# A change to a kernel

A Trainium2 kernel in Tile. Each change is traced through the code before it is run; then its result is given, and at the end why.

## The inputs

From the reference program:

~~~python
D_MODEL = 2048
BATCH = 1
SEQ = 256
DEPTH = 1
GDN_HEADS = D_MODEL // 256
GDN_HEAD_DIM = 128
GDN_WIDTH = GDN_HEADS * GDN_HEAD_DIM
CONV_WIDTH = 4
CHUNK = 64
DSA_HEADS = D_MODEL // 256
DSA_HEAD_DIM = 128
DSA_WIDTH = DSA_HEADS * DSA_HEAD_DIM
IDX_HEADS = D_MODEL // 256
IDX_HEAD_DIM = 64
TOPK_MAX = 256
Q_BLOCK = 128
REL_BUCKETS = 32
REL_MAX_DIST = 128
D_FF = -(-8 * D_MODEL // (3 * 256)) * 256
DEEPNORM_ALPHA = (2 * DEPTH) ** 0.25
DEEPNORM_BETA = (8 * DEPTH) ** -0.25
LN_EPS = 1e-5
RMS_EPS = 1e-6
SPLIT_SIZES = (
    3 * GDN_WIDTH,
    GDN_HEADS,
    GDN_HEADS,
    GDN_WIDTH,
    DSA_WIDTH, DSA_WIDTH, DSA_WIDTH,
    IDX_HEADS * IDX_HEAD_DIM,
    IDX_HEAD_DIM,
    IDX_HEADS,
    D_MODEL,
    D_MODEL,
)
D_IN = sum(SPLIT_SIZES)
kernel_name = 'hybrid_gdn_dsa_deepnorm_block'
_drawn_inputs = setup_inputs
def setup_inputs(seed: int = 0) -> dict:
    key = jax.random.key(seed)
    ks = jax.random.split(key, 16)
    f32 = jnp.float32
    def nrm(k, shape, scale):
        return jax.random.normal(k, shape, f32) * scale
    x = nrm(ks[0], (BATCH, SEQ, D_MODEL), 1.0)
    rel_bias = nrm(ks[1], (REL_BUCKETS, DSA_HEADS), 0.5)
    w_in = nrm(ks[2], (DEPTH, D_MODEL, D_IN), D_MODEL ** -0.5)
    conv_w = nrm(ks[3], (DEPTH, CONV_WIDTH, 3 * GDN_WIDTH), CONV_WIDTH ** -0.5)
    a_log = jnp.log(jax.random.uniform(ks[4], (DEPTH, GDN_HEADS), f32, 1.0, 16.0))
    dt = jnp.exp(jax.random.uniform(ks[5], (DEPTH, GDN_HEADS), f32, math.log(1e-3), math.log(1e-1)))
    dt_bias = dt + jnp.log(-jnp.expm1(-dt))
    gdn_norm_w = 1.0 + nrm(ks[6], (DEPTH, GDN_HEAD_DIM), 0.02)
    w_branch_a = nrm(ks[7], (DEPTH, GDN_WIDTH, D_MODEL), GDN_WIDTH ** -0.5)
    w_branch_b = nrm(ks[8], (DEPTH, DSA_WIDTH, D_MODEL), DSA_WIDTH ** -0.5)
    w_out = nrm(ks[9], (DEPTH, D_MODEL, D_MODEL), DEEPNORM_BETA * D_MODEL ** -0.5)
    ln1_g = 1.0 + nrm(ks[10], (DEPTH, D_MODEL), 0.02)
    ln1_b = nrm(ks[11], (DEPTH, D_MODEL), 0.02)
    w_ffn_in = nrm(ks[12], (DEPTH, D_MODEL, 2 * D_FF), D_MODEL ** -0.5)
    w_ffn_out = nrm(ks[13], (DEPTH, D_FF, D_MODEL), DEEPNORM_BETA * D_FF ** -0.5)
    ln2_g = 1.0 + nrm(ks[14], (DEPTH, D_MODEL), 0.02)
    ln2_b = nrm(ks[15], (DEPTH, D_MODEL), 0.02)
    return {'x': x, 'rel_bias': rel_bias, 'w_in': w_in, 'conv_w': conv_w, 'a_log': a_log,
            'dt_bias': dt_bias, 'gdn_norm_w': gdn_norm_w, 'w_branch_a': w_branch_a,
            'w_branch_b': w_branch_b, 'w_out': w_out, 'ln1_g': ln1_g, 'ln1_b': ln1_b,
            'w_ffn_in': w_ffn_in, 'w_ffn_out': w_ffn_out, 'ln2_g': ln2_g, 'ln2_b': ln2_b}
def setup_inputs(seed=0):
    import zlib
    import numpy as np
    out = dict(_drawn_inputs(seed))
    spreads = {}
    factors = {'gdn_norm_w': 23.3,
     'ln1_g': 2.751,
     'ln1_b': 2.789,
     'ln2_g': 21.509,
     'ln2_b': 21.274,
     'rel_bias': 6.121}
    for name, (base, spread) in spreads.items():
        noise = np.random.default_rng([zlib.crc32(name.encode()), seed]).standard_normal(out[name].shape)
        drawn = base * np.exp(spread * noise) if base else spread * noise
        out[name] = __import__('jax').numpy.asarray(drawn.astype(out[name].dtype))
    for name, factor in factors.items():
        out[name] = (out[name] * factor).astype(out[name].dtype)
    return out
~~~

## The kernel

This version passes the check below. Parts that the changes do not touch are left out, as marked.

~~~python
import math
from contextlib import ExitStack
import concourse.bass as bass
import concourse.tile as tile
from concourse import mybir
from concourse._compat import with_exitstack
F32 = mybir.dt.float32
F32R = mybir.dt.float32r
U32 = mybir.dt.uint32
AF = mybir.ActivationFunctionType
OP = mybir.AluOpType
AX = mybir.AxisListType
PSUM = bass.MemoryType.PSUM
DRAM = bass.MemoryType.DRAM
P = 128
S = 256
D = 2048
KT = D // P
H = 8
NTB = S // P
D_FF = 5632
FT = D_FF // P
ALPHA = 2.0 ** 0.25
LN_EPS = 1e-5
RMS_EPS = 1e-6
HD_SCALE = 128 ** -0.5
BIG = 1e30
TAKEN = -3e38
TOPK = 64
LEAD = 70
LN1_AHEAD = ((20, 20, 20), (38, 32, 22))
X1T_WAIT = (4, 5)
INV_WAIT = 6
VT_WAIT = 6
N_WARM = 9
C_ID, C_TRI, C_ONE, C_M1, C_M2, C_M3, C_LV, C_SH = 0, 128, 256, 384, 512, 640, 768, 960
C_N = 1088
@with_exitstack
def block_kernel(ctx: ExitStack, tc: tile.TileContext, xT, x, cpack, onehot, relb, convw, alog, dtb, gnw,
                 ws, wws, win, wba, wbb, wo, wfi, wfg, wfo, ln1g, ln1b, ln2g, ln2b, out):
    nc = tc.nc
    cst = ctx.enter_context(tc.tile_pool(name="cst", bufs=1, side="left"))
    wp = ctx.enter_context(tc.tile_pool(name="wp", bufs=4, side="left"))
    sm = ctx.enter_context(tc.tile_pool(name="sm", bufs=1, side="left"))
    acc = ctx.enter_context(tc.tile_pool(name="acc", bufs=4, space=PSUM))
    aux = ctx.enter_context(tc.tile_pool(name="aux", bufs=4, space=PSUM))
    dr = ctx.enter_context(tc.tile_pool(name="dr", bufs=1, space=DRAM))
    def ps_aux():
        return aux.tile([P, 512], F32, name="aux", tag="aux")
    def ps_acc():
        return acc.tile([P, 512], F32, name="acc", tag="acc")
    ident = cst.tile([P, P], F32, name="ident")
    ctx.enter_context(tc.manual_schedule(engines={mybir.EngineType.PE, mybir.EngineType.SP}))
    def chunk(src, pool=None, lead=LEAD):
        n = src.shape[1]
        pool = pool or wp
        with tc.high_priority(offset=lead):
            raw = wp.tile([P, n], F32, name="raw", tag="raw")
            nc.sync.dma_start(raw, src)
            hi = pool.tile([P, n], F32R, name="hi", tag="hi")
            nc.scalar.copy(hi, raw)
            lo = pool.tile([P, n], F32R, name="lo", tag="lo")
            nc.vector.tensor_sub(lo, raw, hi.bitcast(F32))
        return hi, lo
    chains = []
    done = {}
    clock = [0]
    def start(gen):
        chains.append([gen, clock[0]])
    def tick():
        clock[0] += 1
        for ch in list(chains):
            wait = ch[1]
            if isinstance(wait, str):
                if wait not in done or done[wait] >= clock[0]:
                    continue
            elif wait > clock[0]:
                continue
            try:
                n = next(ch[0])
            except StopIteration:
                chains.remove(ch)
                continue
            ch[1] = n if isinstance(n, str) else clock[0] + n
    def event(name):
        done[name] = clock[0]
    def finish():
        while chains:
            tick()
    def ws_mm(pss, hi, lo, k0, kn, rh, rl, ncol):
        per = hi.shape[1] // (ncol * P)
        hv = hi.rearrange("p (k c) -> p k c", k=per)
        lv = lo.rearrange("p (k c) -> p k c", k=per)
        for kk in range(per):
            k = k0 + kk
            for c in range(ncol):
                o = pss[c // 2][:, (c % 2) * S:(c % 2 + 1) * S]
                wh = hv[:, kk, c * P:(c + 1) * P]
                wl = lv[:, kk, c * P:(c + 1) * P]
                nc.tensor.matmul(o, wh, rh[:, k, :], start=(k == 0 and c % 2 == 0), stop=False,
                                 skip_group_check=True)
                nc.tensor.matmul(o, wh, rl[:, k, :], start=False, stop=False, skip_group_check=True)
                nc.tensor.matmul(o, wl, rh[:, k, :], start=False, stop=(k == kn - 1),
                                 skip_group_check=True)
    def group_ws(srcs):
        pss = [ps_acc(), ps_acc()]
        for ci, src in enumerate(srcs):
            hi, lo = chunk(src)
            hv = hi.rearrange("p (k c) -> p k c", k=4)
            lv = lo.rearrange("p (k c) -> p k c", k=4)
            for kk in range(4):
                k = 4 * ci + kk
                cs = [slice(c * P, (c + 1) * P) for c in range(2)]
                for c in range(2):
                    nc.tensor.matmul(pss[c], hv[:, kk, cs[c]], X2[k // 4][:, k % 4], start=(k == 0), stop=False,
                                     skip_group_check=True)
                for c in range(2):
                    nc.tensor.matmul(pss[c][:, :S], lv[:, kk, cs[c]], xh[:, k, :], start=False, stop=(k == KT - 1),
                                     skip_group_check=True)
            tick()
        return pss
    def join(dst, ps):
        t = p1.tile([P, S], F32, name="half2", tag="half2", bufs=2)
        nc.scalar.copy(t, ps[:, S:])
        nc.vector.tensor_add(dst, ps[:, :S], t)
    def xs_mm(ps, hi, lo, ci, n, lh, ll, tb):
        hv = hi.rearrange("p (k c) -> p k c", k=2)
        lv = lo.rearrange("p (k c) -> p k c", k=2)
        for kk in range(2):
            k = 2 * ci + kk
            xh = lh[:, k, tb * P:(tb + 1) * P]
            xl = ll[:, k, tb * P:(tb + 1) * P]
            nc.tensor.matmul(ps, xh, hv[:, kk], start=(k == 0), stop=False)
            nc.tensor.matmul(ps, xh, lv[:, kk], start=False, stop=False)
            nc.tensor.matmul(ps, xl, hv[:, kk], start=False, stop=(k == 2 * n - 1))
    def block_xs(srcs, lh, ll):
        pss = [ps_acc(), ps_acc()]
        for ci, src in enumerate(srcs):
            hi, lo = chunk(src)
            for tb in range(NTB):
                xs_mm(pss[tb], hi, lo, ci, len(srcs), lh, ll, tb)
            tick()
        return pss
    def block_xs_stag(srcs, lh, ll, extra, after):
        pss = [ps_acc(), ps_acc()]
        n = len(srcs)
        held = []
        for ci, src in enumerate(srcs):
            hi, lo = chunk(src, extra if n - 8 <= ci < n - 4 else None)
            xs_mm(pss[0], hi, lo, ci, n, lh, ll, 0)
            if ci < n - 8:
                xs_mm(pss[1], hi, lo, ci, n, lh, ll, 1)
            else:
                held.append((ci, hi, lo))
            tick()
        after(0, pss[0])
        for ci, hi, lo in held:
            xs_mm(pss[1], hi, lo, ci, n, lh, ll, 1)
            tick()
        after(1, pss[1])
    def split(hi, lo, src):
        nc.scalar.copy(hi, src)
        nc.vector.tensor_sub(lo, src, hi.bitcast(F32))
    def bc(ap, shape):
        return ap.to_broadcast(shape)
    padp = ctx.enter_context(tc.tile_pool(name="padp", bufs=1, side="right"))
    pad = padp.tile([P, 24], F32, name="pad")
    nc.vector.memset(pad, 0.0)
    pads = sm.tile([P, 16], F32, name="pads")
    nc.vector.memset(pads, 0.0)
    xs_ = ExitStack()
    xpool = xs_.enter_context(tc.tile_pool(name="xp", bufs=1, side="right"))
    X2 = [xpool.tile([P, KT // 4, 2, S], F32R, name=f"X2_{i}") for i in range(4)]
    XH = [t[:, :, 0] for t in X2]
    XL = [t[:, :, 1] for t in X2]
    class KV:
        def __init__(self, tiles):
            self.t = tiles
        def __getitem__(self, idx):
            p, k, r = idx
            return self.t[k // 4][p, k % 4, r]
    xh, xl = KV(XH), KV(XL)
    ph1 = ExitStack()
    p1 = ph1.enter_context(tc.tile_pool(name="p1", bufs=1, side="left"))
    def T(name, shape, dtype=F32):
        return p1.tile(shape, dtype, name=name)
# ... lines 187 to 208 left out
    def C(o, n=P, p=P):
        return cp[:p, o - P:o - P + n]
    def t16(name):
        return T(name, [P, NTB, H])
    bidx = [0]
    def w_in_block():
        b = bidx[0]
        bidx[0] += 1
        return [win[b, i] for i in range(8)]
    gidx = [0]
    def groups(chain, ev, *args):
        for c in (0, 2):
            b = gidx[0]
            gidx[0] += 1
            start(chain(c, group_ws([wws[b, k] for k in range(4)]), ev if c else None, *args))
    def join_chain(c, pss, ev, dst, free=None):
        if free:
            yield free
        for i, ps in enumerate(pss):
            join(dst[:, c + i], ps)
        if ev:
            event(ev)
    def need(*names):
        for n in names:
            assert n in done, n
    xraw = [s_vT, s_rv.rearrange("p a h d -> p (a h) d").rearrange("p (k two) d -> p k (two d)", two=2)]
    wsr = s_mn.rearrange("p a h d -> p (a h d)")
    wsh = oh_.rearrange("p h t -> p (h t)")
    wsl = ol_.rearrange("p h t -> p (h t)")
    warm = sm.tile([P, 1], F32, name="warm")
    nc.vector.memset(warm, 0.0)
    nc.scalar.copy(warm, warm)
    nc.vector.memset(s_bm[:, 0], 0.0)
    a = ps_aux()
    for _ in range(N_WARM):
        nc.tensor.matmul(a[:, :P], s_bm[:, 0, :P], s_bm[:, 0, P:], start=True, stop=True)
    pk = ps_aux()
    pss = [ps_acc(), ps_acc()]
    srcs = w_in_block()
    for i in range(8):
        k0 = 2 * i
        parts = [srcs[i]] if i > 2 else [srcs[i][:, :512], srcs[i][:, 512:]]
        for j, src in enumerate(parts):
            k, n = k0 + j, 2 // len(parts)
            xr = xraw[k // 8][:, k % 8:k % 8 + n, :]
            nc.sync.dma_start(xr, xT[:, k:k + n, :])
            split(XH[k // 4][:, k % 4:k % 4 + n], XL[k // 4][:, k % 4:k % 4 + n], xr)
            hi, lo = chunk(src, lead=0)
            ws_mm(pss, hi, lo, k0 + j, KT, xh, xl, 4)
        if i % 2:
            ww = slice((i - 1) * 256, (i + 1) * 256)
            nc.sync.dma_start(wsr[:, ww], ws[i // 2])
            split(wsh[:, ww], wsl[:, ww], wsr[:, ww])
            ws_mm([pk], wsh[:, ww], wsl[:, ww], k0 - 2, KT, xh, xl, 1)
        if i == 5:
            nc.sync.dma_start(ident, cpack[:, C_ID:C_ID + P])
            nc.sync.dma_start(cp, cpack[:, P:])
            for dst, src in ((cw, convw), (alog_t, alog), (dtb_t, dtb), (oneh[:32, :384], onehot),
                             (oneh[:32, 384:392], relb), (gnw_t, gnw)):
                nc.sync.dma_start(dst, src)
    smT = T("smT", [P, S])
    nc.scalar.copy(smT, pk[:, :S])
    kiT = T("kiT", [P, S])
    smt = T("smt", [P, NTB, 24])
    tab = T("tab", [H, 384])
    d_tab = dr.tile([16, H, 384], F32, name="d_tab")
# ... lines 275 to 277 left out
    half = t16("half")
    nc.gpsimd.memset(half, -0.5)
    def rsqrt(dst, src, n):
        nc.gpsimd.tensor_tensor(dst, src, n, op=OP.pow)
    def taps(y, src, c):
        nc.scalar.activation(y, src, AF.Copy, scale=cw[:, c, 3:4])
        for j in (1, 2, 3):
            nc.vector.scalar_tensor_tensor(y[:, j:], src[:, :S - j], cw[:, c, 3 - j:4 - j], y[:, j:],
                                           op0=OP.mult, op1=OP.add)
    def conv_first(dst, pss):
        for i in range(4):
            taps(dst[:, i, :], pss[i // 2][:, (i % 2) * S:(i % 2 + 1) * S], 8 + i)
        nc.scalar.activation(dst[:, 0:4], dst[:, 0:4], AF.Silu)
    def conv_chain(c, pss, ev, dst, c0):
        pres = []
        for ps in pss:
            pre = p1.tile([P, S], F32, name="pre", tag="pre", bufs=2)
            join(pre, ps)
            pres.append(pre)
        yield 1
        for i, pre in enumerate(pres):
            taps(dst[:, c + i, :], pre, c0 + c + i)
        yield 1
# ... lines 301 to 303 left out
    def v4(a):
        return a.rearrange("p (h j) -> p h j", h=4)
    def quad(fn):
        a = ps_aux()
        for i in range(4):
            fn(a[:, i * P:(i + 1) * P], i)
        return a
    def gates_chain():
        yield 1
        a = ps_aux()
        nc.tensor.matmul(a[:, :S], C(C_SH, P, 64), smT[0:64, :], start=True, stop=True)
        nc.vector.tensor_copy(kiT, a[:, :S])
        a = ps_aux()
        for tb in range(NTB):
            nc.tensor.transpose(a[:, tb * 24:(tb + 1) * 24], smT[64:88, tb * P:(tb + 1) * P], ident[64:88, 64:88])
        nc.vector.tensor_copy(smt.rearrange("p a b -> p (a b)"), a[:, :48])
        a = ps_aux()
        nc.tensor.matmul(a[:H, :384], oneh[:32, 384:392], oneh[:32, :384], start=True, stop=True)
        nc.scalar.copy(tab, a[:H, :384])
# ... lines 323 to 359 left out
        for tb in range(NTB):
# ... lines 361 to 372 left out
    def sumsq_q(h0):
        sq = s_ak.rearrange("p (h t) -> p h t", h=4)
        nc.scalar.activation(sq, s_qT[:, h0:h0 + 4], AF.Square)
        yield 3
        for tb in range(NTB):
            a = quad(lambda o, i: nc.tensor.transpose(o, sq[:, i, tb * P:(tb + 1) * P], ident))
            nc.vector.tensor_reduce(ssq[:, tb, h0:h0 + 4, None], v4(a), axis=AX.X, op=OP.add)
    rk2, rk, nb, nbe, rkb = t16("rk2"), t16("rk"), t16("nb"), t16("nbe"), t16("rkb")
    rq2, rq, fo = t16("rq2"), t16("rq"), t16("fo")
    d_m = dr.tile([4, NTB * H, 32, 32], F32, name="d_m")
    d_x = dr.tile([4, NTB * H, 32, 32], F32, name="d_x")
    def merge(b):
        n = P // (2 * b)
        hi = (64, P) if n == 1 else (0, P)
# ... lines 387 to 437 left out
        for tb in range(NTB):
            for hh in range(2):
                def gram(o, i):
                    kk = s_kT[:, hh * 4 + i, tb * P:(tb + 1) * P]
                    nc.tensor.matmul(o, kk, kk, start=True, stop=True)
# ... lines 443 to 504 left out
        for tb in range(NTB):
# ... lines 506 to 517 left out
    def heads4(fn):
        for hh in range(2):
            a = quad(lambda o, i: fn(o, hh * 4 + i))
            yield v4(a), slice(hh * 4, hh * 4 + 4)
    def mm1(o, l, r):
        nc.tensor.matmul(o, l, r, start=True, stop=True)
    def value_chain():
# ... lines 525 to 534 left out
        for a, hs in heads4(lambda o, h: nc.tensor.transpose(o, s_kT[:, h, 0:P], ident)):
            nc.vector.tensor_mul(kdec[:, hs], a, bc(kd[:, hs, None], [P, 4, P]))
        for a, hs in heads4(lambda o, h: mm1(o, s_u[:, h, :], s_rv[:, 0, h, :])):
            nc.scalar.copy(vn[:, 0, hs], a)
        yield 2
        for a, hs in heads4(lambda o, h: mm1(o, kdec[:, h, :], vn[:, 0, h, :])):
            nc.scalar.copy(st[:, hs], a)
        yield 1
        for a, hs in heads4(lambda o, h: mm1(o, s_in[:, 0, h, :], vn[:, 0, h, :])):
            nc.scalar.copy(so[:, 0, hs], a)
        yield 1
        for a, hs in heads4(lambda o, h: mm1(o, s_kT[:, h, P:], st[:, h, :])):
# ... lines 547 to 551 left out
        for a, hs in heads4(lambda o, h: mm1(o, s_qT[:, h, P:], st[:, h, :])):
            nc.vector.tensor_mul(so[:, 1, hs], a, bc(egc[:, 1, hs, None], [P, 4, P]))
        yield 1
        for a, hs in heads4(lambda o, h: mm1(o, s_u[:, H + h, :], s_rv[:, 1, h, :])):
# ... lines 556 to 558 left out
        for a, hs in heads4(lambda o, h: mm1(o, s_in[:, 1, h, :], vn[:, 1, h, :])):
            nc.vector.tensor_add(so[:, 1, hs], a, so[:, 1, hs])
        for tb in range(NTB):
            sqo = vn[:, tb]
            nc.scalar.activation(sqo, so[:, tb], AF.Square)
            nc.vector.tensor_reduce(fo[:, tb, :, None], sqo, axis=AX.X, op=OP.add)
        nc.vector.scalar_tensor_tensor(fo, fo, 1.0 / P, rq2, op0=OP.mult, op1=OP.mult)
        nc.vector.tensor_scalar(fo, fo, RMS_EPS, None, op0=OP.add)
        rsqrt(fo, fo, half)
        nc.gpsimd.tensor_mul(fo, fo, rq)
        event("o")
    qiT = s_bm[:, 0:4]
    am = {}
    def index_chain():
        yield "qi"
        yield 1
        for tb in range(NTB):
# ... lines 576 to 578 left out
            for g0 in range(0, H, 2 * nh):
                pair = [ps_aux(), ps_aux()]
                for i in range(2 * nh):
                    h = g0 + i
                    hp = slice((h % 2) * 64, (h % 2) * 64 + 64)
                    nc.tensor.matmul(pair[h % 2][:, (i // 2) * ns:(i // 2 + 1) * ns],
                                     qiT[hp, h // 2, tb * P:(tb + 1) * P], kiT[hp, :ns], start=True, stop=True)
                for odd in range(2):
                    rel = p1.tile([P, 512], F32, name="rel", tag="rel", bufs=2)
                    nc.scalar.activation(rel, pair[odd], AF.Relu)
                    for i in range(nh):
# ... lines 590 to 592 left out
                        if h == 0:
                            nc.vector.tensor_scalar(sc, r, wcol, None, op0=OP.mult)
                        else:
                            nc.vector.scalar_tensor_tensor(sc, r, wcol, sc, op0=OP.mult, op1=OP.add)
                yield 2
            nc.vector.tensor_add(sc[:, ns - P:], sc[:, ns - P:], C(C_M3))
# ... lines 599 to 601 left out
            for r in range(TOPK // 8):
                nc.vector.max(m8, cur)
                nc.vector.match_replace(wk, m8, cur, TAKEN)
                cur = wk
            nc.vector.tensor_scalar(wk, wk, 0.5 * TAKEN, -BIG, op0=OP.is_gt, op1=OP.mult)
            nc.vector.tensor_add(wk[:, ns - P:], wk[:, ns - P:], C(C_M3))
            am[tb] = wk
        for b in range(8):
            nc.gpsimd.dma_start(s_bm[b * 16:(b + 1) * 16],
                                bass.AP(tensor=d_tab.tensor, offset=d_tab.offset + 127 - 16 * b,
                                        ap=[[H * 384 - 1, 16], [384, H], [1, S]]))
        event("mask")
# ... lines 614 to 618 left out
    def attend_chain():
        yield "kb"
        yield "mask"
        yield "o"
        yield 1
        for tb in range(NTB):
            ns = P * (tb + 1)
            nh = 512 // ns
            L = lg[tb]
            nc.gpsimd.tensor_tensor(L, s_bm[:, :, S - ns:], bc(am[tb][:, None, :], [P, H, ns]), op=OP.add)
            for g0 in range(0, H, nh):
                a = ps_aux()
                for i in range(nh):
                    h = g0 + i
                    mm1(a[:, i * ns:(i + 1) * ns], qbT[:, h, tb * P:(tb + 1) * P], kbv[:, h, :ns])
                lv = L[:, g0:g0 + nh]
                nc.vector.scalar_tensor_tensor(lv, a.rearrange("p (h t) -> p h t", h=nh), HD_SCALE, lv,
                                               op0=OP.mult, op1=OP.add)
                if g0 + nh == 4:
                    yield 1
            mx = T(f"mx{tb}", [P, H])
            nc.vector.tensor_reduce(mx[:, :, None], L, axis=AX.X, op=OP.max, negate=True)
            sume = T(f"sume{tb}", [P, H])
            for h in range(H):
                nc.scalar.activation(L[:, h], L[:, h], AF.Exp, bias=mx[:, h:h + 1], accum_out=sume[:, h:h + 1])
            nc.vector.reciprocal(sume, sume)
            for h in range(H):
                nc.vector.tensor_scalar(L[:, h], L[:, h], sume[:, h:h + 1], None, op0=OP.mult)
            yield 1
        event("lg")
        yield 4
        for a, hs in heads4(lambda o, h: nc.tensor.transpose(o, lg[0][:, h, :], ident)):
            nc.scalar.copy(pt0[:, hs], a)
        yield 1
        for q in range(4):
            a = quad(lambda o, i: nc.tensor.transpose(o, lg[1][:, q * 2 + i // 2, (i % 2) * P:(i % 2 + 1) * P], ident))
            dst = pt1[:, q * 4:q * 4 + 4].rearrange("p h d -> p (h d)")
            if q % 2:
                nc.vector.tensor_copy(dst, a)
            else:
                nc.scalar.copy(dst, a)
            if q == 1:
                yield 1
        yield "vb"
        yield 2
        for tb in range(NTB):
            for hh in range(2):
                def pv(o, i):
                    h = hh * 4 + i
                    for kb in range(tb + 1):
                        nc.tensor.matmul(o, vb[:, kb, h * P:(h + 1) * P], pt0[:, h] if tb == 0 else pt1[:, h * 2 + kb],
                                         start=(kb == 0), stop=(kb == tb))
                a = quad(pv)
                hs = slice(hh * 4, hh * 4 + 4)
                split(oh_[:, hs, tb * P:(tb + 1) * P], ol_[:, hs, tb * P:(tb + 1) * P], v4(a))
            yield 1
        event("ob")
    zt = s_rv.rearrange("p a h d -> p a (h d)")
    def out_gate_chain():
        yield "z"
        nc.scalar.activation(s_rv, s_rv, AF.Silu)
        nc.gpsimd.tensor_tensor(s_rv.rearrange("p a h d -> p (a h) d"), s_rv.rearrange("p a h d -> p (a h) d"),
                                bc(gnw_t[:, None, :], [P, NTB * H, P]), op=OP.mult)
        for tb in range(NTB):
            for h in range(H):
                nc.vector.scalar_tensor_tensor(so[:, tb, h], so[:, tb, h], fo[:, tb, h:h + 1], s_rv[:, tb, h],
                                               op0=OP.mult, op1=OP.mult)
                if h % 4 == 3:
                    yield 2
        yield "bb"
        yield 2
        for tb in range(NTB):
            for a, hs in heads4(lambda o, h: nc.tensor.transpose(o, so[:, tb, h, :], ident)):
                split(oh_[:, hs, tb * P:(tb + 1) * P], ol_[:, hs, tb * P:(tb + 1) * P], a)
            yield 1
        event("oa")
    for ch in (gates_chain, key_chain, query_chain, value_chain, index_chain, attend_chain, out_gate_chain):
        start(ch())
    conv_first(s_kT, pss)
    event("kc0")
    for dst, h0, c0, ev in ((s_kT, 4, 12, "kc1"), (s_qT, 0, 0, "qc0"), (s_qT, 4, 4, "qc1"),
# ... lines 700 to 702 left out
    def token_block(dst, j, *free):
        pss = block_xs(w_in_block(), xh, xl)
        need(*free)
        for tb, ps in enumerate(pss):
            nc.scalar.copy(dst[:, tb, j * 512:(j + 1) * 512], ps)
    groups(join_chain, None, qbT[:, :4], "vt")
    groups(join_chain, None, qbT[:, 4:])
    groups(join_chain, None, kbv[:, :4], "inv")
    groups(join_chain, "kb", kbv[:, 4:], "inv")
    def gate(dst):
        for j in range(4):
            for tb, ps in enumerate(block_xs(w_in_block(), xh, xl)):
                nc.scalar.activation(dst[tb][:, j * 512:(j + 1) * 512], ps, AF.Sigmoid)
    def rows(t):
        return t.rearrange("p h t -> p (h t)")
    def transposed_split(src, j, tb):
        a = quad(lambda o, i: nc.tensor.transpose(o, src[tb][:, (j * 4 + i) * P:(j * 4 + i + 1) * P], ident))
        split(XH[j][:, :, tb * P:(tb + 1) * P], XL[j][:, :, tb * P:(tb + 1) * P], v4(a))
    def merged_chain(j):
        yield 1
        for tb in range(NTB):
            with tc.high_priority(offset=LEAD):
                transposed_split(ga, j, tb)
            yield 1
# ... lines 727 to 737 left out
    for j in range(4):
        js = slice(j * 512, (j + 1) * 512)
        for tb, ps in enumerate(block_xs([wbb[j, k] for k in range(4)], oh_, ol_)):
            nc.vector.tensor_mul(gb[tb][:, js], ps, gb[tb][:, js])
    event("bb")
# ... lines 743 to 745 left out
    for j in range(4):
        js = slice(j * 512, (j + 1) * 512)
        for tb, ps in enumerate(block_xs([wba[j, k] for k in range(4)], oh_, ol_)):
            gv = ga[tb][:, js]
            nc.vector.tensor_mul(gv, ps, gv)
            nc.vector.tensor_add(gv, gv, gb[tb][:, js])
        start(merged_chain(j))
    first = block_xs([wo[0, i] for i in range(8)], xh, xl)
    assert not chains
    ph1.close()
    rp = ctx.enter_context(tc.tile_pool(name="rp", bufs=1, side="left", reuse_waits="tile"))
    x1 = [rp.tile([P, D], F32, name=f"x1_{tb}") for tb in range(NTB)]
    for tb in range(NTB):
        nc.gpsimd.dma_start(x1[tb], x[:, tb, :])
    fh = ExitStack()
    hp_ = fh.enter_context(tc.tile_pool(name="hp", bufs=1, side="left", reuse_waits="tile"))
    hH, hL = [], []
    def h_tiles(pool, n):
        for _ in range(n):
            i = len(hH)
            hH.append(pool.tile([P, 4, S], F32R, name=f"hH{i}"))
            hL.append(pool.tile([P, 4, S], F32R, name=f"hL{i}"))
    h_tiles(hp_, 5)
    l1 = ExitStack()
    gp = l1.enter_context(tc.tile_pool(name="gp1", bufs=1, side="left", reuse_waits="tile"))
    ex = l1.enter_context(tc.tile_pool(name="ex1", bufs=4, side="left", reuse_waits="tile"))
    stats = {}
    hv = sm.tile([P, 1], F32, name="hv")
    nc.gpsimd.memset(hv, -0.5)
    def ln_load(pool, gsrc, bsrc):
        gt = pool.tile([P, D], F32, name="lng")
        bt = pool.tile([P, D], F32, name="lnb")
        nc.gpsimd.dma_start(gt, bass.AP(tensor=gsrc.tensor, offset=gsrc.offset, ap=[[0, P], [1, D]]))
        nc.gpsimd.dma_start(bt, bass.AP(tensor=bsrc.tensor, offset=bsrc.offset, ap=[[0, P], [1, D]]))
        return gt, bt
    def add_res(tb, j, ps):
        v = x1[tb][:, j * 512:(j + 1) * 512]
        nc.vector.scalar_tensor_tensor(v, v, ALPHA, ps, op0=OP.mult, op1=OP.add)
        if j == 0:
            stats[tb] = sm.tile([P, 4, 6], F32, name="stats", tag="stats", bufs=2)
        nc.vector.bn_stats(stats[tb][:, j, :], v)
    def ln(tb, gt, bt, after, ahead=(0, 0, 0)):
        def first(j):
            v = x1[tb][:, j * 512:(j + 1) * 512]
            nc.vector.scalar_tensor_tensor(v, v, mv[:, 0:1], gt[:, j * 512:(j + 1) * 512],
                                           op0=OP.subtract, op1=OP.mult)
        def second(j):
            v = x1[tb][:, j * 512:(j + 1) * 512]
            nc.vector.scalar_tensor_tensor(v, v, rs, bt[:, j * 512:(j + 1) * 512], op0=OP.mult, op1=OP.add)
            after(j, v)
        with tc.high_priority(offset=ahead[0]):
            mv = sm.tile([P, 2], F32, name="mv", tag="mv", bufs=2)
            nc.vector.bn_aggr(mv, stats[tb].rearrange("p a b -> p (a b)"))
            ve = sm.tile([P, 1], F32, name="ve", tag="ve", bufs=2)
            nc.vector.tensor_scalar(ve, mv[:, 1:2], LN_EPS, None, op0=OP.add)
            rs = sm.tile([P, 1], F32, name="rs", tag="rs", bufs=2)
            rsqrt(rs, ve, hv)
            first(0)
        with tc.high_priority(offset=ahead[1]):
            second(0)
        with tc.high_priority(offset=ahead[2]):
            for j in (1, 2, 3):
                first(j)
                second(j)
    g1, b1 = ln_load(gp, ln1g, ln1b)
    for j in range(3):
        for tb, ps in enumerate(first if j == 0 else block_xs([wo[j, i] for i in range(8)], xh, xl)):
            add_res(tb, j, ps)
    def x1T_chain(tb):
        yield X1T_WAIT[tb]
        for j in range(4):
            with tc.high_priority(offset=3 * LEAD):
                transposed_split(x1, j, tb)
            yield 1 + tb
    def wo_last(tb, ps):
        ahead = LN1_AHEAD[tb]
        with tc.high_priority(offset=ahead[0]):
            add_res(tb, 3, ps)
        ln(tb, g1, b1, lambda j, v: None, ahead)
        start(x1T_chain(tb))
    block_xs_stag([wo[3, i] for i in range(8)], xh, xl, ex, wo_last)
    fp = xs_.enter_context(tc.tile_pool(name="fp", bufs=2, side="right", reuse_waits="tile"))
    def gated(tb, ps):
        pv = ps.rearrange("p (f two c) -> p f two c", two=2, c=P)
        sg = fp.tile([P, 2, P], F32, name="sg", tag="sg")
        nc.scalar.activation(sg, pv[:, :, 0, :], AF.Silu)
        nc.vector.tensor_mul(sg, pv[:, :, 1, :], sg)
        return sg
    def h_chain(tb, sg):
        yield 2
        a = ps_aux()
        for i in range(2):
            nc.tensor.transpose(a[:, i * P:(i + 1) * P], sg[:, i, :], ident)
        ts = slice(tb * P, tb * P + P)
        split(hH[0][:, 0:2, ts], hL[0][:, 0:2, ts], a[:, :2 * P].rearrange("p (k t) -> p k t", k=2))
    block_xs_stag([wfi[k] for k in range(8)], xh, xl, ex, lambda tb, ps: start(h_chain(tb, gated(tb, ps))))
    l1.close()
    hp2 = fh.enter_context(tc.tile_pool(name="hp2", bufs=1, side="left", reuse_waits="tile"))
    h_tiles(hp2, 6)
    def f_chain(f, pss):
        yield 1
        t = fp.tile([P, 2, S], F32, name="ft", tag="ft")
        for i, ps in enumerate(pss):
            nc.scalar.copy(t[:, i], ps[:, S:])
            nc.vector.tensor_add(t[:, i], ps[:, :S], t[:, i])
        yield 1
        nc.scalar.activation(t[:, 0], t[:, 0], AF.Silu)
        nc.vector.tensor_mul(t[:, 1], t[:, 1], t[:, 0])
        yield 1
        split(hH[f // 4][:, f % 4], hL[f // 4][:, f % 4], t[:, 1])
    for f in range(2, FT):
        start(f_chain(f, group_ws([wfg[f - 2, k] for k in range(4)])))
    finish()
    xs_.close()
    hh_, hl_ = KV(hH), KV(hL)
    g2p = fh.enter_context(tc.tile_pool(name="gp2", bufs=1, side="right", reuse_waits="tile"))
    ex2 = fh.enter_context(tc.tile_pool(name="ex2", bufs=4, side="left", reuse_waits="tile"))
    g2, b2 = ln_load(g2p, ln2g, ln2b)
    for j in range(3):
        for tb, ps in enumerate(block_xs([wfo[j, i] for i in range(FT // 2)], hh_, hl_)):
            add_res(tb, j, ps)
    def fo_last(tb, ps):
        add_res(tb, 3, ps)
        ln(tb, g2, b2, lambda j, v: (nc.sync if j % 2 else nc.scalar).dma_start(
            out[tb * P:(tb + 1) * P, j * 512:(j + 1) * 512], v))
    block_xs_stag([wfo[3, i] for i in range(FT // 2)], hh_, hl_, ex2, fo_last)
    assert not chains
    fh.close()
def _consts():
    import numpy as np
    p = np.arange(P)
    c = np.zeros((P, C_N), np.float32)
    c[:, C_ID:C_ID + P] = np.eye(P)
    c[:, C_TRI:C_TRI + P] = p[:, None] <= p[None, :]
    c[:, C_ONE:C_ONE + P] = 1.0
    c[:, C_M1:C_M1 + P] = np.where(p[None, :] < p[:, None], 0.0, -BIG)
    c[:, C_M2:C_M2 + P] = np.where(p[None, :] >= p[:, None], 0.0, -BIG)
    c[:, C_M3:C_M3 + P] = np.where(p[None, :] <= p[:, None], 0.0, -BIG)
    for lv in range(3):
        b = 16 << lv
        n = 64 // b
        col = (np.arange(n)[:, None] * 2 * b + np.zeros((1, b), int)).reshape(-1)
        c[:, C_LV + 64 * lv:C_LV + 64 * (lv + 1)] = (p[:, None] // b * b) == col[None, :]
    c[:64, C_SH:C_SH + 64] = np.eye(64)
    c[:64, C_SH + 64:C_SH + 128] = np.eye(64)
    dist = np.maximum(255 - np.arange(384), 0)
    ratio = np.log(np.maximum(dist, 1).astype(np.float32) / np.float32(16)) / np.float32(math.log(8.0))
    large = np.minimum(16 + (ratio * np.float32(16)).astype(np.int32), 31)
    bucket = np.where(dist < 16, dist, large)
    oh = (np.arange(32)[:, None] == bucket[None, :]).astype(np.float32)
    return c, oh
def _arrays(i):
    import numpy as np
    def ca(a):
        return np.ascontiguousarray(a)
    x = np.asarray(i["x"])[0]
    w = np.asarray(i["w_in"])[0]
    def tiled(m, kt, ncol=512):
        k, n = m.shape
        return ca(m.reshape(k // (kt * P), kt, P, n // ncol, ncol).transpose(3, 0, 2, 1, 4)
                  .reshape(n // ncol, k // (kt * P), P, kt * ncol))
    o = dict(qkv=0, a=3072, b=3080, z=3088, qb=4112, kb=5136, vb=6160, qi=7184, ki=7696, wi=7760, ga=7768, gb=9816)
    small = np.concatenate([w[:, o["ki"]:o["ki"] + 64], w[:, o["wi"]:o["wi"] + 8], w[:, o["a"]:o["a"] + 8],
                            w[:, o["b"]:o["b"] + 8], np.zeros((D, 40), w.dtype)], axis=1)
    seq = [(1024, 1024), (0, 1024), (2048, 1024), (o["qi"], 512), (o["qb"], 1024), (o["kb"], 1024),
           (o["vb"], 1024), (o["z"], 1024), (o["gb"], 2048), (o["ga"], 2048)]
    wi = np.concatenate([w[:, s:s + n] for s, n in seq], axis=1)
    fm = slice(512, 1024 * 5 + 512)
    tm = np.concatenate([wi[:, :512], wi[:, fm.stop:]], axis=1)
    wf = np.asarray(i["w_ffn_in"])[0]
    wf = ca(wf.reshape(D, 2, FT, P).transpose(0, 2, 1, 3).reshape(D, 2 * D_FF))
    c, oh = _consts()
    cw = np.asarray(i["conv_w"])[0]
    return {
        "xT": ca(x.T.reshape(KT, P, S).transpose(1, 0, 2)),
        "x": ca(x.reshape(NTB, P, D).transpose(1, 0, 2)),
        "cpack": c,
        "onehot": oh,
        "relb": ca(np.asarray(i["rel_bias"])),
        "convw": ca(cw.T.reshape(24, P, 4).transpose(1, 0, 2)),
        "alog": ca(np.broadcast_to(np.asarray(i["a_log"]), (P, H))),
        "dtb": ca(np.broadcast_to(np.asarray(i["dt_bias"]), (P, H))),
        "gnw": ca(np.broadcast_to(np.asarray(i["gdn_norm_w"]), (P, P))),
        "ws": tiled(small, 4, P)[0],
        "wws": tiled(wi[:, fm], 4, 256),
        "win": tiled(tm, 2),
        "wba": tiled(np.asarray(i["w_branch_a"])[0], 2),
        "wbb": tiled(np.asarray(i["w_branch_b"])[0], 2),
        "wo": tiled(np.asarray(i["w_out"])[0], 2),
        "wfi": tiled(wf[:, :512], 2)[0],
        "wfg": tiled(wf[:, 512:], 4, 256),
        "wfo": tiled(np.asarray(i["w_ffn_out"])[0], 2),
        "ln1g": ca(np.asarray(i["ln1_g"])[0]),
        "ln1b": ca(np.asarray(i["ln1_b"])[0]),
        "ln2g": ca(np.asarray(i["ln2_g"])[0]),
        "ln2b": ca(np.asarray(i["ln2_b"])[0]),
    }
def kernel(**inputs):
    import numpy as _np
    import concourse.bacc as _bacc
    import concourse.tile as _tile
    from concourse.bass_utils import run_bass_kernel_spmd as _run
    nc = _bacc.Bacc("TRN2", target_bir_lowering=False, num_devices=1)
    arrays, args = {}, []
    for name, a in _arrays(inputs).items():
        arrays[f"in_{name}_dram"] = a
        args.append(nc.dram_tensor(f"in_{name}_dram", a.shape, mybir.dt.from_np(a.dtype), kind="ExternalInput").ap())
    args.append(nc.dram_tensor("out_0_dram", (S, D), F32, kind="ExternalOutput").ap())
    with _tile.TileContext(nc) as tc:
        block_kernel(tc, *args)
    r = _run(nc, [arrays], core_ids=[0])
    return r.results[0]["out_0_dram"].reshape(1, S, D)
~~~

## The check

Each version is built for the chip and then run in the instruction-level simulator with its race detector on. The run must end, and the outputs must be finite and agree with the reference within bounds. A version can fail by a data race, a semaphore race, a deadlock, NaN or inf, wrong values, a read of memory that it has not written, or a refusal by the build. The simulator fills memory that was never written with NaN and refuses most reads of bytes that still belong to an earlier tile. Tile gives a tile its slot at its first write; tiles of one tag take their slots in the order in which the code first writes them, while other ready work may be reordered; a deadlock over slots is found when the kernel is built. The race detector takes semaphore waits and drains, with what follows from them, as order. Queue order serves between TensorE's matmuls and transposes, except in the row-tile case below; on another engine it does not order a compute instruction's write after an earlier compute instruction's read, whatever the distance. It also counts as data races, when nothing orders them, two engines on one PSUM bank and 32-partition quadrant, reads included; two matmuls from different row tiles of one tiling mode into one bank and quadrant; and two Pool instructions in which different Q7 cores both read or both write the same 16 partitions, the cores being counted from each operand's start partition. A wait on an engine's compute instruction covers its earlier compute instructions. Most reads of SBUF or PSUM bytes last written under another tensor's name are refused, padding included.

## Change 1, to the kernel above

~~~diff
--- before.py
+++ after.py
@@ -32,6 +32,8 @@
 X1T_WAIT = (4, 5)
 INV_WAIT = 6
 VT_WAIT = 6
+WQ = tuple(range(2, 20, 2))
+HELD = 4
 N_WARM = 9
 C_ID, C_TRI, C_ONE, C_M1, C_M2, C_M3, C_LV, C_SH = 0, 128, 256, 384, 512, 640, 768, 960
 C_N = 1088
@@ -842,7 +844,7 @@
     l1.close()
     hp2 = fh.enter_context(tc.tile_pool(name="hp2", bufs=1, side="left", reuse_waits="tile"))
     h_tiles(hp2, 6)
-    def f_chain(f, pss):
+    def f_chain(f, pss, hq):
         yield 1
         t = fp.tile([P, 2, S], F32, name="ft", tag="ft")
         for i, ps in enumerate(pss):
@@ -850,25 +852,162 @@
             nc.vector.tensor_add(t[:, i], ps[:, :S], t[:, i])
         yield 1
         nc.scalar.activation(t[:, 0], t[:, 0], AF.Silu)
-        nc.vector.tensor_mul(t[:, 1], t[:, 1], t[:, 0])
-        yield 1
-        split(hH[f // 4][:, f % 4], hL[f // 4][:, f % 4], t[:, 1])
+        hs = t[:, 1] if hq is None else hq[:, f % 2]
+        nc.vector.tensor_mul(hs, t[:, 1], t[:, 0])
+        yield 1
+        split(hH[f // 4][:, f % 4], hL[f // 4][:, f % 4], hs)
+        if f // 2 in WQ and f % 2:
+            yield 1
+            a1, a2, b2 = hq[:, 0, :P], hq[:, 0, P:], hq[:, 1, P:]
+            g = fp.tile([P, 4, P], F32, name="fg", tag="fg", bufs=1)
+            nc.vector.tensor_sub(g[:, 0], a2, b2)
+            nc.vector.tensor_sub(g[:, 1], a1, g[:, 0])
+            nc.vector.tensor_sub(g[:, 2], a2, a1)
+            nc.vector.tensor_sub(g[:, 3], hq[:, 1, :P], g[:, 1])
+            gs = fp.tile([P, 2, 4, P], F32R, name="gs", tag="gs")
+            split(gs[:, 0], gs[:, 1], g)
+            nc.gpsimd.dma_start(d_g[WQ.index(f // 2)], gs.rearrange("p a b t -> p (a b t)").bitcast(F32))
+    d_g = dr.tile([len(WQ), P, 1024], F32, name="d_g")
+    hq = None
     for f in range(2, FT):
-        start(f_chain(f, group_ws([wfg[f - 2, k] for k in range(4)])))
+        if f // 2 in WQ and f % 2 == 0:
+            hq = fp.tile([P, 2, S], F32, name="hq", tag="hq")
+        start(f_chain(f, group_ws([wfg[f - 2, k] for k in range(4)]), hq if f // 2 in WQ else None))
     finish()
     xs_.close()
     hh_, hl_ = KV(hH), KV(hL)
+    mp_ = fh.enter_context(tc.tile_pool(name="mp", bufs=1, side="right", reuse_waits="tile"))
+    def pair_chunks(g, q, pool=None):
+        return [chunk(wfo[g, 2 * q + i], pool) for i in range(2)]
+    def mm3(o, xh, xl, hi, lo, first, last):
+        nc.tensor.matmul(o, xh, hi, start=first, stop=False)
+        nc.tensor.matmul(o, xh, lo, start=False, stop=False)
+        nc.tensor.matmul(o, xl, hi, start=False, stop=last)
+    def plain(bank, cks, q, j, n, tb):
+        k = 2 * q + (j + n) % 2
+        ts = slice(tb * P, tb * P + P)
+        hi, lo = cks[j]
+        cs = slice(n * 512, (n + 1) * 512)
+        mm3(bank[2 * tb + n], hh_[:, k, ts], hl_[:, k, ts], hi[:, cs], lo[:, cs],
+            q == 0 and j == 0, q == FT // 2 - 1 and j == 1)
+    def plain_pair(bank, g, q):
+        cks = pair_chunks(g, q)
+        for j in range(2):
+            for n in range(2):
+                for tb in range(NTB):
+                    plain(bank, cks, q, j, n, tb)
+            tick()
+    def seven_pair(bank, wbank, g, q):
+        gt = wq.tile([P, 2, 4, P], F32R, name="gt", tag="gt", bufs=3)
+        with tc.high_priority(offset=LEAD):
+            ra = wp.tile([P, 1024], F32, name="raw", tag="raw")
+            nc.sync.dma_start(ra, wfo[g, 2 * q])
+            rb = wp.tile([P, 1024], F32, name="raw", tag="raw")
+            nc.sync.dma_start(rb, wfo[g, 2 * q + 1])
+            nc.sync.dma_start(gt.rearrange("p a b t -> p (a b t)").bitcast(F32), d_g[WQ.index(q)])
+            def parts(src, tag, pool, bufs):
+                n = src.shape[1]
+                hi = pool.tile([P, n], F32R, name=tag + "hi", tag=tag + "hi", bufs=bufs)
+                nc.scalar.copy(hi, src)
+                lo = pool.tile([P, n], F32R, name=tag + "lo", tag=tag + "lo", bufs=bufs)
+                nc.vector.tensor_sub(lo, src, hi.bitcast(F32))
+                return [(hi[:, i:i + 512], lo[:, i:i + 512]) for i in range(0, n, 512)]
+            b11, b22 = parts(ra, "", wp, None)
+            b21, = parts(rb[:, :512], "", wp, None)
+            b12 = rb[:, 512:]
+            t13 = wq.tile([P, 1024], F32, name="wt", tag="wt")
+            nc.vector.tensor_tensor(t13.rearrange("p (a n) -> p a n", a=2), ra.rearrange("p (a n) -> p a n", a=2),
+                                    bc(b12[:, None, :], [P, 2, 512]), op=OP.add)
+            t24 = wq.tile([P, 1024], F32, name="wt", tag="wt")
+            nc.vector.tensor_add(t24[:, :512], t13[:, :512], ra[:, 512:])
+            nc.vector.tensor_add(t24[:, 512:], t24[:, :512], rb[:, :512])
+            t1, t3 = parts(t13, "t", wq, 4)
+            t2, t4 = parts(t24, "t", wq, 4)
+        ka, kb = 2 * q, 2 * q + 1
+        t0, t1s = slice(0, P), slice(P, S)
+        first, last = q == WQ[0], q == wlast[g]
+        mm3(wbank[0], hh_[:, ka, t0], hl_[:, ka, t0], *b11, first, last)
+        mm3(bank[1], gt[:, 0, 3], gt[:, 1, 3], *b22, False, False)
+        mm3(bank[0], hh_[:, kb, t0], hl_[:, kb, t0], *b21, False, False)
+        tick()
+        mm3(wbank[1], gt[:, 0, 0], gt[:, 1, 0], *t1, first, last)
+        mm3(wbank[3], gt[:, 0, 2], gt[:, 1, 2], *t3, first, last)
+        mm3(wbank[2], gt[:, 0, 1], gt[:, 1, 1], *t2, first, last)
+        mm3(bank[2], hh_[:, kb, t1s], hl_[:, kb, t1s], *t4, False, False)
+        tick()
+    def out_block(tb, g, n):
+        j = 2 * g + n
+        return x1[tb][:, j * 512:(j + 1) * 512]
+    def seven_chain(g, wbank):
+        p1_, n5, n6, n7 = wbank
+        v11, v12, v21, v22 = (out_block(tb, g, n) for tb in range(NTB) for n in range(2))
+        def scaled(v, other, op=OP.add):
+            nc.vector.scalar_tensor_tensor(v, v, ALPHA, other, op0=OP.mult, op1=op)
+        yield 1
+        m = mp_.tile([P, 512], F32, name="wm", tag="wm")
+        nc.scalar.copy(m, n6)
+        scaled(v11, p1_)
+        nc.vector.tensor_sub(m, m, p1_)
+        yield 1
+        scaled(v12, m)
+        nc.vector.tensor_add(v12, v12, n5)
+        yield 1
+        nc.vector.tensor_add(m, m, n7)
+        scaled(v21, m, OP.subtract)
+        yield 1
+        scaled(v22, m)
+        nc.vector.tensor_add(v22, v22, n5)
+    def add_out(tb, g, n, ps):
+        v = out_block(tb, g, n)
+        nc.vector.tensor_add(v, v, ps)
+        if 2 * g + n == 0:
+            stats[tb] = sm.tile([P, 4, 6], F32, name="stats", tag="stats", bufs=2)
+        nc.vector.bn_stats(stats[tb][:, 2 * g + n, :], v)
+    wlast = (WQ[-1], WQ[-2])
+    wqs = ExitStack()
+    wq = wqs.enter_context(tc.tile_pool(name="wq", bufs=2, side="left", reuse_waits="tile"))
+    def group(g, ps_std, ps_w, n):
+        bank = [ps_std() for _ in range(4)]
+        wbank = [ps_w() for _ in range(4)]
+        for q in range(n):
+            if q in WQ and q <= wlast[g]:
+                seven_pair(bank, wbank, g, q)
+                if q == wlast[g]:
+                    start(seven_chain(g, wbank))
+            else:
+                plain_pair(bank, g, q)
+        return bank
+    bank = group(0, ps_acc, ps_aux, FT // 2)
+    assert not chains
+    for tb in range(NTB):
+        for n in range(2):
+            add_out(tb, 0, n, bank[2 * tb + n])
+    bank = group(1, ps_aux, ps_acc, FT // 2 - HELD)
+    wqs.close()
     g2p = fh.enter_context(tc.tile_pool(name="gp2", bufs=1, side="right", reuse_waits="tile"))
     ex2 = fh.enter_context(tc.tile_pool(name="ex2", bufs=4, side="left", reuse_waits="tile"))
     g2, b2 = ln_load(g2p, ln2g, ln2b)
-    for j in range(3):
-        for tb, ps in enumerate(block_xs([wfo[j, i] for i in range(FT // 2)], hh_, hl_)):
-            add_res(tb, j, ps)
-    def fo_last(tb, ps):
-        add_res(tb, 3, ps)
+    held = []
+    for q in range(FT // 2 - HELD, FT // 2):
+        cks = pair_chunks(1, q, ex2 if q < FT // 2 - HELD // 2 else None)
+        for j in range(2):
+            for n in range(2):
+                plain(bank, cks, q, j, n, 0)
+            tick()
+        held.append((q, cks))
+    finish()
+    def ln2(tb):
         ln(tb, g2, b2, lambda j, v: (nc.sync if j % 2 else nc.scalar).dma_start(
             out[tb * P:(tb + 1) * P, j * 512:(j + 1) * 512], v))
-    block_xs_stag([wfo[3, i] for i in range(FT // 2)], hh_, hl_, ex2, fo_last)
+    for n in range(2):
+        add_out(0, 1, n, bank[n])
+    ln2(0)
+    for n in range(2):
+        for q, cks in held:
+            for j in range(2):
+                plain(bank, cks, q, j, n, 1)
+        add_out(1, 1, n, bank[2 + n])
+    ln2(1)
     assert not chains
     fh.close()
 def _consts():
@@ -904,6 +1043,11 @@
         k, n = m.shape
         return ca(m.reshape(k // (kt * P), kt, P, n // ncol, ncol).transpose(3, 0, 2, 1, 4)
                   .reshape(n // ncol, k // (kt * P), P, kt * ncol))
+    def paired(m):
+        v = m.reshape(FT // 2, 2, P, 2, 2, 512)
+        c = [np.stack([v[:, j, :, :, 0], v[:, 1 - j, :, :, 1]], axis=3) for j in range(2)]
+        v = np.stack(c, axis=1)
+        return ca(v.transpose(3, 0, 1, 2, 4, 5).reshape(2, FT, P, 1024))
     o = dict(qkv=0, a=3072, b=3080, z=3088, qb=4112, kb=5136, vb=6160, qi=7184, ki=7696, wi=7760, ga=7768, gb=9816)
     small = np.concatenate([w[:, o["ki"]:o["ki"] + 64], w[:, o["wi"]:o["wi"] + 8], w[:, o["a"]:o["a"] + 8],
                             w[:, o["b"]:o["b"] + 8], np.zeros((D, 40), w.dtype)], axis=1)
@@ -934,7 +1078,7 @@
         "wo": tiled(np.asarray(i["w_out"])[0], 2),
         "wfi": tiled(wf[:, :512], 2)[0],
         "wfg": tiled(wf[:, 512:], 4, 256),
-        "wfo": tiled(np.asarray(i["w_ffn_out"])[0], 2),
+        "wfo": paired(np.asarray(i["w_ffn_out"])[0]),
         "ln1g": ca(np.asarray(i["ln1_g"])[0]),
         "ln1b": ca(np.asarray(i["ln1_b"])[0]),
         "ln2g": ca(np.asarray(i["ln2_g"])[0]),
~~~

### Trace

1. The hunks, in diff order.
- Constants: `WQ` = 2,4,...,18 (nine pairs), `HELD` = 4.
- `f_chain`: takes `hq`. For pairs in `WQ` it builds `g`, splits it into `gs` and stores it to `d_g`. New fp tags: hq (2), fg (1), gs (2).
- Down-projection: `plain_pair`, `seven_pair`, `seven_chain`, `add_out`, `group`. New pools are mp (right, "wm") and wq (left, "gt" 3, "wt" 2, "thi" 4, "tlo" 4). PSUM is split as four acc and four aux banks.
- Tail: held chunks, then `ln2`.
- Host: `paired` replaces `tiled` for wfo.

2. Layout of wfo. `m.reshape(22, 2, P, 2, 2, 512)` has axes q, j, p, g, n, c. `c[j]` holds row tile j with n=0, then row tile 1-j with n=1, giving (22,P,2,2,512). After the stack on axis 1 and transpose(3,0,1,2,4,5) the shape is (2,22,2,P,2,512), reshaped to (2,44,P,1024). So `wfo[g,2q]` = [B11 | B22] and `wfo[g,2q+1]` = [B21 | B12]. In `plain`, `k = 2 * q + (j + n) % 2` gives 2q, 2q+1, 2q+1, 2q for (j,n) = (0,0),(0,1),(1,0),(1,1). This matches the layout.

3. Left-hand factors. In `hq`, slot 0 is tile 2q and slot 1 is tile 2q+1, with tokens split at P. So a1=A11, a2=A21, b2=A22, and `hq[:, 1, :P]`=A12. Then g0=A21-A22, g1=A11-A21+A22, g2=A21-A11, g3=A12-A11+A21-A22. The host layout gives t1=B11+B12, t3=B22+B12, t2=B11+B12+B22, t4=t2+B21.

4. Do the seven products give the four blocks?
- C11: p1 + A12·B21. Correct.
- C12: n6-p1+n5 = A11B12 + (A11-A21+A22)B22. Adding g3·B22 from `bank[1]` leaves A11B12+A12B22. Correct.
- m after `+ n7`: -A21B11 + A22(B11+B12+B22). `scaled(v21, m, OP.subtract)` negates only m, and `bank[2]` adds A22·t4, leaving A21B11+A22B21. Correct.
- C22: m+n5 = A21B12+A22B22, and `bank[3]` gets nothing in these pairs. Correct.
ALPHA is applied once to each of the four blocks per group by `scaled`; `add_out` only adds.

5. Is each accumulation opened and closed once? For `bank`, start is `q == 0 and j == 0`, which reaches all four banks, each a full 2 KiB tile; stop is q=21, j=1. `wbank` starts at q=2 and stops at `wlast[g]`, 18 or 16. In group 1, q=18 falls in the held loop and is done plainly, so nothing is lost or doubled. One tile per bank means no start clears another group's bits, the hazard described in the Trainium skill's PSUM page.

6. Tick counts. In group 0, `start(seven_chain)` follows q=18; pairs 19, 20, 21 give six ticks. The chain uses tick 1 for its first yield, then 2, 3, 4, and ends at tick 5, so `assert not chains` holds. In group 1 it starts after q=16; q=17 gives two ticks, the held loop eight, then `finish()`. All of `scaled` is traced before `add_out(0, 1, ...)`.

7. Who writes hq and gs before they are read? At f=4 `hq` is made; chain 4 writes `hq[:, 0]` at its third tick, in group 5. Chain 5 writes `hq[:, 1]` in group 6, then reads both halves at its fifth tick. Chain 4's whole work precedes. A middle pair, f=20,21, repeats this; the last is f=36,37, well inside the loop. `gs` is fully written by `split` (1024 elements), stored to `d_g[WQ.index(f // 2)]`, and every index 0..8 is stored before `finish()` returns. Reads use the same index. Order through DRAM is a tracked dependency on `d_g`, so the load waits for the store's completion.

8. Is the load into `gt` legal? Both DMA sides are float32 through `bitcast`, so no cast is asked of the SP queue, in line with the Trainium skill's DMA page that casts belong to GpSimd. The bytes were already rounded when ACT and DVE wrote `gs` as F32R. The Trainium skill does not say whether a builder demands an F32R-typed writer for an F32R matmul operand; this remains a build risk.

9. SBUF during the seven-product phase, bytes per partition: ident 512; wp 3×4×4096=49152; printed sm tiles about 512; pad 96; x1 16384; h tiles 22×4096=90112; wq 12288+8192+16384+16384=53248; mp 2048. The sum is 212064, against about 208 KiB (about 212,800), leaving about 700. During the gate phase, while gp1 and ex1 are still open: left 512+49152+512+16384+40960+16384+32768=156672; right 96+32768+fp (2048+4096+4096+2048+8192=20480)=53344; total 210016. It fits as well. Replacing gp1 and ex1 by hp2, also 49152, keeps that total. Lines 187 to 208 are left out; a sizable further cst or sm tile there would break the first sum, but `T(...)` being defined just before them points to p1, which is closed by then.

10. Pool stacks. Left: hp, hp2, wq, closed by `wqs.close()` before ex2 opens. Right: padp, then mp after `xs_.close()`, then g2p. The order is last in, first out.

11. Can slots deadlock? Per seven pair: two raw, two hi, two lo of wp's four; one gt of three; two wt of two; two thi and two tlo of four. `t13` and `t24` fill the two wt slots and are freed by their splits, which need only ACT, DVE and thi and tlo slots freed by earlier PE work. The fourth `gt` needs the slot that PE frees when it finishes the first pair, whose loads are already issued. Held chunks: q=18,19 take four ex2 slots and q=20,21 take four wp slots, which is exactly enough. No cycle appears.

12. PSUM rotation. Group 1 takes aux for `bank`; its previous holders are `wbank` of group 0, read by a chain already traced. Its `wbank` takes acc, released by the first `add_out` calls. ACT reads n6 while DVE reads p1_, which are different banks. Each DVE instruction has one PSUM input, such as `scaled(v11, p1_)`.

13. Stats. `2 * g + n == 0` allocates once per tb with two slots; columns 0,1 come from group 0 and 2,3 from group 1, after the final add. `ln2(0)` runs with all four written, and `ln2(1)` likewise. The output DMAs from SP come after every weight load in SP's order, so they hold none back.

14. Weighing. Algebra, packing, flags, ticks and slots all close. The riskiest new access is the F32R `gt` read by TensorE after a float32 DRAM round trip; full coverage by `split(gs[:, 0], gs[:, 1], g)` and the tracked `d_g` dependency close it for data. What remains is the tight space sum and the builder's view of that bitcast. The forecast is a pass.

Verdict before the run: it passes the check (chance of passing: 80 in 100).

### Result

The version passed the check. It also gave the right result on a Trainium2 chip.

## Why change 1 passed

A near version read memory that it had not written, or went out of bounds:

~~~text
RuntimeError: Attempt to read data for psum tensor acc_10997 (id: 281) accessed memory that's potentially conflicting with
  - acc_10880 (line 53, id: 278)
~~~

From that version to this one:

~~~diff
--- before.py
+++ after.py
@@ -880,21 +880,21 @@
     def pair_chunks(g, q, pool=None):
         return [chunk(wfo[g, 2 * q + i], pool) for i in range(2)]
-    def part(cks, i, n):
-        hi, lo = cks[(i + n) % 2]
-        return hi[:, n * 512:(n + 1) * 512], lo[:, n * 512:(n + 1) * 512]
     def mm3(o, xh, xl, hi, lo, first, last):
         nc.tensor.matmul(o, xh, hi, start=first, stop=False)
         nc.tensor.matmul(o, xh, lo, start=False, stop=False)
         nc.tensor.matmul(o, xl, hi, start=False, stop=last)
-    def plain(bank, cks, q, i, n, tb):
-        k = 2 * q + i
+    def plain(bank, cks, q, j, n, tb):
+        k = 2 * q + (j + n) % 2
         ts = slice(tb * P, tb * P + P)
-        mm3(bank[2 * tb + n], hh_[:, k, ts], hl_[:, k, ts], *part(cks, i, n), k == 0, k == FT - 1)
+        hi, lo = cks[j]
+        cs = slice(n * 512, (n + 1) * 512)
+        mm3(bank[2 * tb + n], hh_[:, k, ts], hl_[:, k, ts], hi[:, cs], lo[:, cs],
+            q == 0 and j == 0, q == FT // 2 - 1 and j == 1)
     def plain_pair(bank, g, q):
         cks = pair_chunks(g, q)
         for j in range(2):
-            for i, n in ((j, 0), (1 - j, 1)):
+            for n in range(2):
                 for tb in range(NTB):
-                    plain(bank, cks, q, i, n, tb)
+                    plain(bank, cks, q, j, n, tb)
             tick()
     def seven_pair(bank, wbank, g, q):
@@ -992,6 +992,6 @@
         cks = pair_chunks(1, q, ex2 if q < FT // 2 - HELD // 2 else None)
         for j in range(2):
-            for i, n in ((j, 0), (1 - j, 1)):
-                plain(bank, cks, q, i, n, 0)
+            for n in range(2):
+                plain(bank, cks, q, j, n, 0)
             tick()
         held.append((q, cks))
@@ -1005,6 +1005,6 @@
     for n in range(2):
         for q, cks in held:
-            for i in range(2):
-                plain(bank, cks, q, i, n, 1)
+            for j in range(2):
+                plain(bank, cks, q, j, n, 1)
         add_out(1, 1, n, bank[2 + n])
     ln2(1)
~~~

The easiest place to break was the packing that puts B12 in the same chunk as B21. In `plain`, `k = 2 * q + (j + n) % 2` makes the n=1 banks meet tile 1 before tile 0. The flags must therefore follow issue order. The version writes `q == 0 and j == 0` and `q == FT // 2 - 1 and j == 1`, so every one of the four banks opens with a start matmul and closes with its last.

The near version took `k == 0, k == FT - 1` while looping `for i, n in ((j, 0), (1 - j, 1))`. At q=0, j=0, n=1 it had i=1 and k=1, so the first matmul into `bank[1]` and `bank[3]` carried start=False. That is an accumulation onto a bank whose bytes still belonged to an earlier `acc` tile, which fits the message about `acc_10997` and `acc_10880`. The message does not name the matmul; one of these two banks is likely.

The later start at k=0 would also have discarded the k=1 product (not run that far). The rule is in the Trainium skill's PSUM page: for a group alone in its bank, as here, the first matmul must carry the start flag unless the bank was first set to 0, and one without it adds where the written bit is set. The refusal of bytes of an earlier tile is the simulator's.

The trace in hindsight. The forecast was right. Step 5 decided it: start at `q == 0 and j == 0` reaches all four banks and stop falls at q=21, j=1; step 2 supplies the tile order that makes this matter. Step 5 did not say that a flag tied to k would open the n=1 banks late. Two doubts are settled by the result: step 8's question about the `bitcast` load into `gt`, and step 9's sum of 212064 bytes, about 700 under about 212,800, which rested on unprinted lines holding no further large `cst` or `sm` tile.

To carry over. When a change reorders contraction tiles differently for different PSUM banks, check for each bank that the matmul issued first carries start and the one issued last carries stop, rather than those with the lowest and highest tile index.
